# A change to a kernel

A Trainium2 kernel in raw Bass. Each change is traced through the code before it is run; then its result is given, and at the end why.

## The inputs

From the reference program:

~~~python
D_MODEL = 1024
BATCH = 1
SEQ = 512
DEPTH = 1
CHUNK = 64
QBLOCK = 128
SB_HEADS = 8
SB_HEAD_DIM = 64
SB_WIDTH = SB_HEADS * SB_HEAD_DIM
HG_HEADS = 8
HG_KDIM = 64
HG_VDIM = 64
HG_WIDTH = HG_HEADS * HG_KDIM
HG_VWIDTH = HG_HEADS * HG_VDIM
N_BRANCHES = 2
N_GROUPS = 4
EXPERTS_PER_GROUP = 4
N_EXPERTS = N_GROUPS * EXPERTS_PER_GROUP
TOP_K_INNER = 2
D_EXPERT = 512
IN_COLS = 3 * SB_WIDTH + 2 * HG_WIDTH + 2 * HG_VWIDTH + N_BRANCHES * D_MODEL
EPS = 1e-6
MEM_LEN = 256
RET_HEADS = 8
RET_DK = 64
RET_DV = 64
RET_CHUNK = 128
RET_WIDTH = RET_HEADS * RET_DV
RET_THETA_BASE = 10000.0
DIFF_HEADS = 4
DIFF_DQK = 64
DIFF_DV = 2 * DIFF_DQK
DIFF_WIDTH = DIFF_HEADS * DIFF_DV
Q_BLOCK = 128
MIX_WIDTH = RET_WIDTH + DIFF_WIDTH
RET_QK_COLS = RET_HEADS * RET_DK
DIFF_QK_COLS = DIFF_HEADS * 2 * DIFF_DQK
IN_SIZES = (RET_QK_COLS, RET_QK_COLS, RET_WIDTH, RET_WIDTH, DIFF_QK_COLS, DIFF_QK_COLS, DIFF_WIDTH)
XATTN_HEADS = 4
XATTN_DH = D_MODEL // XATTN_HEADS
def setup_inputs(seed=0):
    out = dict(first_inputs(seed))
    for name, value in second_inputs(seed + 1).items():
        if name != "x":
            out[name + "_2"] = value
    return out
def setup_inputs(seed=0):
    import zlib
    import numpy as np
    out = dict(_drawn_inputs(seed))
    spreads = {}
    factors = {'hg_norm_g': 3.816,
     'b_router_group': 3.286,
     'b_router_expert': 4.951,
     'diff_q_gain_2': 5.593,
     'diff_k_gain_2': 4.491,
     'diff_subln_2': 6.119,
     'group_scale_2': 4.301,
     'norm_x_2': 8.0,
     'norm_mem_2': 8.0,
     'xq_gain_2': 8.0,
     'xk_gain_2': 8.0,
     'norm_ffn_2': 13.956}
    for name, (base, spread) in spreads.items():
        noise = np.random.default_rng([zlib.crc32(name.encode()), seed]).standard_normal(out[name].shape)
        drawn = base * np.exp(spread * noise) if base else spread * noise
        out[name] = __import__('jax').numpy.asarray(drawn.astype(out[name].dtype))
    for name, factor in factors.items():
        out[name] = (out[name] * factor).astype(out[name].dtype)
    return out
~~~

## The kernel

This version passes the check below. Parts that the changes do not touch are left out, as marked.

~~~python
from contextlib import ExitStack
import numpy as np
import concourse.bass as bass
from concourse import mybir
F32 = mybir.dt.float32
F32R = mybir.dt.float32r
I32 = mybir.dt.int32
U8 = mybir.dt.uint8
ALU = mybir.AluOpType
ACT = mybir.ActivationFunctionType
AX = mybir.AxisListType.X
P = 128
S_LEN = 512
D = 1024
NT = 4
KT = 8
# ... lines 17 to 21 left out
KB = 256
# ... lines 23 to 30 left out
RT_STEP = 2, 5, 19, 24, 25, 26, 29
DF = 3, 1, 3, 3, 2, 3, 3, 3, 7
class Issued:
    def then_inc(self, *_):
        return self
# ... lines 36 to 40 left out
    def mark(self, name, *events, by=1):
        self.n[name] = self.n.get(name, 0) + by
        for e in events:
            assert e not in self.now, e
            self.now[e] = (name, self.n[name])
        return self.sem(name), by
    def at(self, event):
        if event is None or self.known is None:
            return None, 0
        name, value = self.known[event]
        return self.sem(name), value
    def newest(self, name):
        return self.sem(name), self.n.get(name, 0)
class Eng:
# ... lines 55 to 57 left out
    def wait_ge(self, sem, value):
        if self.e is not None and sem is not None and self.seen.get(sem.name, 0) < value:
            self.seen[sem.name] = value
            self.e.wait_ge(sem, value)
# ... lines 62 to 65 left out
    def activation(self, out, in_, f, scale=1.0, bias=0.0, accum=None):
        return self.e.activation(out, in_, f, scale=scale, bias=bias, accum_out=accum) if self.e else Issued()
    def copy(self, out, in_, scale=1.0):
        return self.e.activation(out, in_, ACT.Copy, scale=scale) if self.e else Issued()
    def tensor_copy(self, out, in_):
        return self.e.tensor_copy(out, in_) if self.e else Issued()
    def tt(self, out, a, b, op):
        return self.e.tensor_tensor(out, a, b, op) if self.e else Issued()
    def ts(self, out, a, s1, s2, op0, op1=None):
# ... lines 75 to 79 left out
    def stt(self, out, a, s, b, op0, op1):
        return self.e.scalar_tensor_tensor(out=out, in0=a, scalar=s, in1=b, op0=op0, op1=op1) if self.e else Issued()
# ... lines 82 to 134 left out
    def buf(self, use):
        return self.aps[self.place.get(use, 0) % len(self.aps)]
    def old(self, use):
        n = self.place[use] - len(self.aps)
        return ("free", self.uses[n]) if n >= 0 else None
class Banks:
    def __init__(self, banks, groups):
        self.banks, self.groups = banks, groups
# ... lines 143 to 146 left out
    def use(self, group, name):
        of = self.groups[group]
        n = of[self.next[group] % len(of)]
        self.next[group] += 1
        old = self.holder.get(n)
        self.holder[n], self.place[name] = name, n
        return self.banks[n], None if old is None else ("free", old)
    def ap(self, name):
        return self.banks[self.place.get(name, 0)]
# ... lines 156 to 196 left out
    at, where = 0, {}
# ... lines 198 to 204 left out
    at, where = 0, {}
# ... lines 206 to 224 left out
    half = 32
# ... lines 226 to 248 left out
def _build(nc, t, ctx, force_dense):
# ... lines 250 to 255 left out
    at, mark, newest = counts.at, counts.mark, counts.newest
# ... lines 257 to 260 left out
    R1, R2 = place("R1", 40, 16), place("R2", 56, 16)
    AH, AL = place("AH", 72, 16, F32R), place("AL", 88, 16, F32R)
    YH, YL = place("YH", 104, 8, F32R), place("YL", 112, 8, F32R)
# ... lines 264 to 279 left out
    smalls = sb("smalls", sn)
# ... lines 281 to 289 left out
    banks = Banks(psum, {"main": (0, 1, 2, 3), "zp": (4, 5), "tp": (6,), "op": (7,), "all": tuple(range(8))})
    rings = []
    def ring(aps, uses=()):
        rings.append(Ring(aps, uses))
        return rings[-1]
    def rest(kb, n):
        return REST[:, (kb - 104) * KB:(kb - 104 + n) * KB]
    def sc(name, j=None):
        a, n = sw[name]
        return smalls[:, a:a + n] if j is None else smalls[:, a + j:a + j + 1]
# ... lines 300 to 304 left out
    def stat(n):
        a = st_at[0]
        st_at[0] += n
        assert st_at[0] <= 3 * KB
        return st[:, a:a + n]
    def bc(ap, shape):
        return ap.to_broadcast(shape)
    def split(ap, n):
        w = ap.shape[1] // n
        return [ap[:, i * w:(i + 1) * w] for i in range(n)]
    def four(kb):
        return rest(kb, 8).rearrange("p (k n) -> p k n", k=4)
    def by4(ap):
        return ap.rearrange("p (k n) -> p k n", k=4)
    def cols(ap, j, n=P):
        return ap[:, j * n:(j + 1) * n]
# ... lines 321 to 327 stand in the diff
    taken, held = [0] * 8, [None] * 8
    expert_turns = [5, 7, 2, 0, 1, 3, 6, 4]
    class Slot:
        pass
    def plan_slot(i, src, nk, n, part):
        s = Slot()
        s.number, s.nk, s.n, s.part = len(slots), nk, n, part
        s.src = src
        s.ap, s.low = (x[i][:, 0:nk * n].rearrange("p (k n) -> p k n", k=nk) for x in (slot_mem, slot_low))
        taken[i] += 1
# ... lines 338 to 350 stand in the diff
        for half in range(2):
            src = lines[:, half * 2048:(half + 1) * 2048].rearrange("p (k n) -> p k n", k=4)
            s = plan_slot(expert_turns[sum(x.part == 1 for x in slots) % 8], src, 4, 512, 1)
            WCH.append((s, 0))
            WCH.append((s, 2))
# ... lines 356 to 362 stand in the diff
        plan_seg(f"bh{n}", t["w_branch_hg"][0], 512 * n, 1, nk=4)
    for n in range(2):
# ... lines 365 to 371 stand in the diff
            plan_expert(eg[e], KT)
            plan_expert(eu[e], KT)
        if e > 0:
# ... lines 375 to 395 stand in the diff
        s, q = CH[c]
        return s.ap[:, q, :]
    def high(c):
        return CHH[:, (c % 8) * 512:(c % 8) * 512 + CH[c][0].n]
    def low(c):
        s, q = CH[c]
        return s.low[:, q, :]
# ... lines 403 to 414 left out
        _, nk, nj, _ = SEG[name]
# ... lines 416 to 425 left out
    x3 = R1[:, :].rearrange("p (i d) -> p i d", i=NT)
    masks_f = rest(188, 4)
    hT = [on_k(x[:, :]) for x in (AH, AL)]
# ... lines 429 to 436 left out
    def norm_order(tag, nt, lag):
        out = []
        for n in range(nt + lag):
            out += [("sq", tag, n)] if n < nt else []
# ... lines 441 to 449 stand in the diff
    sbD = ring(split(rest(172, 4), 2), [("sbD", *x) for x in sb_items])
    lbw = stat(20)
    e0, e1, mx, lb, oml = (lbw[:, 4 * i:4 * i + 4] for i in range(5))
    EP = ring(split(rest(160, 4), 2), [("E", p, n) for p in range(4) for n in range(7)])
    KQ = ring(split(rest(164, 4), 2), [("K", p, n) for p in range(4) for n in range(7)])
    SCP = ring(split(rest(168, 8), 2), [("S", p) for p in range(4)])
# ... lines 456 to 459 left out
    x1 = R2[:, :].rearrange("p (i d) -> p i d", i=NT)
    tT = on_k(TT32[:, :])
    tn = R1[:, :].rearrange("p (i d) -> p i d", i=NT)
    scratch2, g2b = rest(124, 4), rest(120, 4)
    ss2, rr = stat(NT), stat(NT)
# ... lines 465 to 473 left out
    rt = rest(128, 3)
# ... lines 475 to 487 left out
    fg, sel1, sel2 = rtile(NT, 4), rtile(16, 4), rtile(16, 4)
# ... lines 489 to 494 left out
    comb = stat(64).rearrange("p (i e) -> p i e", i=NT)
    mem3 = rest(168, 8).rearrange("p (i d) -> p i d", i=2)
    kn = mem3
    mT = [on_k(x[:, :]) for x in (YH, YL)]
# ... lines 499 to 509 stand in the diff
    SG = split(rest(184, 4), 2)
    OB = split(R1[:, 0:8 * KB], 2)
    od = odram.rearrange("(s e) d -> s e d", e=NE)
    YB = [rest(136 + 4 * i, 4) for i in range(8)]
    AD = [by4(x) for x in split(place("AD", 88, 16)[:, :], 2)]
    SGD = by4(rest(168, 8))
# ... lines 516 to 523 stand in the diff
    nlam = lsum[:, 3:4]
    mixT = on_k(R1[:, :])
    dqT, dkT, dv, rqT, rkT, rv, rg = (four(k) for k in (104, 112, 136, 144, 152, 160, 168))
    w_small = rest(176, 16)
# ... lines 528 to 531 left out
    wkr = ring(wk_mem, [("rw", p, hh) for p in range(4) for hh in range(2)])
    dss, dst_, rss = stat(64), stat(32), stat(32)
    cos, sin = by4(cc("cos")), by4(cc("sin"))
# ... lines 535 to 541 stand in the diff
    wxq = ring(split(rest(168, 8), 4), [("hn", f"xq{n}", i) for n in range(2) for i in range(NT)])
    wxw = ring(split(rest(104, 16), 8))
# ... lines 544 to 552 stand in the diff
    def halves(src, k0):
        return [x[:, k0:k0 + 4, :] for x in src]
# ... lines 555 to 557 left out
    def tensor(pe):
        def turn(tag, i, src, event, frees=None, by="pe_turned", group="main"):
# ... lines 560 to 573 left out
        def seg(name, src, ready, way="", rows=False):
            c0, nk, nj, feat = SEG[name]
            bs = [banks.use("main", (way + name, j)) for j in range(nj)]
            for k, j in steps_of(name, rows):
                c = c0 + k
                hi, lo = high(c), low(c)
# ... lines 580 to 602 left out
        def all_of(tag, nt=NT):
# ... lines 604 to 780 left out
        beside = {RT_STEP[0]: lambda: turn_row(3), RT_STEP[1]: lambda: logits(3), RT_STEP[2]: ranks,
# ... lines 782 to 792 left out
        def sparse():
            def times(bs, pairs, w0, n, events):
                for x in range(n):
                    w = w0 + x
                    hi, lo = wide_high(w), wide_low(w)
# ... lines 798 to 1049 left out
        for f in range(0, FT, 4):
            drain(seg(f"fg{f}", h2, all_of("n4")))
            drain(seg(f"fu{f}", h2, all_of("n4")))
# ... lines 1053 to 1055 left out
    def scalar(act):
        def own(x):
            x.then_inc(*mark("act_own"))
            act.wait_ge(*newest("act_own"))
        next_chunk = [0]
        def split_chunks(upto, way=""):
            while next_chunk[0] <= upto < len(CH) and CH[next_chunk[0]][0].part == CH[upto][0].part:
                c = next_chunk[0]
# ... lines 1064 to 1070 stand in the diff
            while n < c + far and n + 1 < len(CH) and CH[n + 1][0].part == CH[c][0].part:
                n += 1
            return n
        def seg(name, evac=None, way="", rows=False, far=5):
# ... lines 1075 to 1083 left out
        def evac_to(name, dst, at_, event, scale=1.0, after=None):
            def evac(j):
                act.wait_ge(*at(("full", name, j)))
                act.wait_ge(*at(after))
                act.copy(dst[:, at_ + j, :], banks.ap((name, j)), scale=scale).then_inc(
                    *mark("act_evac", (event, at_ + j), ("free", (name, j))))
            return evac
        def squares(tag, n, src, ring_, ss, event):
            b = ring_.buf(("sq", tag, n))
            act.wait_ge(*at(event))
# ... lines 1094 to 1105 stand in the diff
                    squares(tag, n, rows[n], scratch, ss, ready(n))
                if n >= lag:
                    i = n - lag
                    b = scratch.buf(("cp", tag, i))
                    act.wait_ge(*at((tag, "rs", i)))
                    act.wait_ge(*at(scratch.old(("cp", tag, i))))
                    act.copy(b, rows[i], scale=r[:, i:i + 1]).then_inc(*mark("act_norm", (tag, "c", i)))
                    waiting.append(i)
# ... lines 1114 to 1123 stand in the diff
            act.wait_ge(*at(ring_.old(("hn", name, i))))
            act.activation(q[:, 0:512], src, ACT.Square).then_inc(*mark("act_norm", (name, "sq", i)))
        act.dma_start(smalls[:, :], t["smalls"]).then_inc(*mark("d_s", "smalls", by=16))
        act.dma_start(x3[:, 0, :], xd[:, 0, :]).then_inc(*mark("d_x0", ("x", 0), by=16))
        act.dma_start(ident, t["consts"][:, 0:P]).then_inc(*mark("d_id", "ident", by=16))
        for i in range(1, NT):
            act.dma_start(x3[:, i, :], xd[:, i, :]).then_inc(*mark(f"d_x{i}", ("x", i), by=16))
# ... lines 1131 to 1175 left out
        for made, event, dst in (("qc", "qh", q_hg), ("gc", "gh", g_hg)):
# ... lines 1177 to 1234 left out
        act.dma_start(bias[:, 0:4], t["b_router_group"].to_broadcast([P, 4])).then_inc(*mark("d_br", "br", by=16))
        act.dma_start(bias[:, 4:20], t["b_router_expert"].to_broadcast([P, 16])).then_inc(*mark("d_br2", "br2", by=16))
        def merged(half):
            def evac(j):
                f = 4 * half + j
                def hi():
                    act.wait_ge(*at(("mu", f)))
                    act.wait_ge(*at(("full", "gh1", 3)))
                    act.copy(mgT[0][:, f, :], sig_s[:, f, :]).then_inc(*mark("act_evac", ("mgh", f)))
                    if f == KT - 1:
                        act.wait_ge(*at(("full", "bh1", 3)))
                        act.dma_start(mem3, t["mem_2"][0].rearrange("(i p) d -> p i d", p=P)).then_inc(*mark("d_mem", "mem", by=16))
                        act.dma_start(x1, xd).then_inc(*mark("d_x2", "x again", by=16))
                act.postpone(1 + 2 * j, hi)
            return evac
        drain(act.stepping(chain(*(seg(f"bh{n}", merged(n)) for n in range(2)))))
# ... lines 1251 to 1262 stand in the diff
            n += 1
            keys_norm(n)
        def row_square(i):
            act.wait_ge(*at(("x1", i, 1)))
            act.wait_ge(*at(("rt", "sq", i - 1) if i else None))
            act.activation(scratch2, x1[:, i, :], ACT.Square, accum=ss2[:, i:i + 1]).then_inc(
                *mark("act_norm", ("rt", "sq", i)))
        def row_turned(i, half):
            act.wait_ge(*at(("tT", "t", i, half)))
            act.copy(tT[:, 4 * half:4 * half + 4, i * P:(i + 1) * P], by4(banks.ap(("tT", i, half)))).then_inc(
# ... lines 1273 to 1280 stand in the diff
        n = 0
        for _ in act.stepping(seg("wo1", rows=True)):
            i, k = divmod(n, KT)
# ... lines 1284 to 1296 stand in the diff
        def last_row():
            row_turned(3, 0)
            row_square(3)
        def group_exp():
            act.wait_ge(*at("ge_sub"))
            act.activation(ge, ge, ACT.Exp).then_inc(*mark("act_route", "ge"))
# ... lines 1303 to 1309 stand in the diff
                                    seg("xk1", far=7))):
            n += 1
            if n in beside:
                beside[n]()
        act.flush()
        def turn_x(e):
            for half in range(2):
                act.wait_ge(*at(("x", "t", e, half)))
                act.wait_ge(*at(("mu", "e", e - 2) if e > 1 else None))
                act.copy(XT[e % 2][0][:, 4 * half:4 * half + 4, :], by4(banks.ap(("x", e, half)))).then_inc(
# ... lines 1320 to 1386 left out
        def dense():
# ... lines 1388 to 1393 left out
            for i in range(NT):
                for half in range(2):
                    act.wait_ge(*at(("tD", "t", i, half)))
                    act.copy(tT[:, 4 * half:4 * half + 4, i * P:(i + 1) * P], by4(banks.ap(("tD", i, half)))).then_inc(
# ... lines 1398 to 1410 left out
        def again():
            next_chunk[0] = first
# ... lines 1413 to 1424 stand in the diff
                def rescaled():
                    act.wait_ge(*at(("row", "x", i)))
                    act.activation(spare[i], xr[:, i, :], ACT.Square, accum=ss2_[:, i:i + 1]).then_inc(
# ... lines 1428 to 1434 stand in the diff
            drain(act.stepping(seg(x, lambda i, x=x: head_squares(x, i, wp.buf(("wp", x, i)), wk))))
        def row_copy(name, dst):
            def evac(i):
# ... lines 1438 to 1441 left out
                act.copy(dst[:, i, :], banks.ap((name, i)), scale=row[:, i:i + 1]).then_inc(
# ... lines 1443 to 1470 left out
        def rk_evac(i):
            def fin():
# ... lines 1473 to 1489 left out
        def split_to(k, event):
            act.wait_ge(*at(event))
            act.wait_ge(*at(("full", "rg", 3)))
            act.copy(h2[0][:, k, :], mixT[:, k, :]).then_inc(*mark("act_evac", ("mxh", k)))
# ... lines 1494 to 1499 left out
            split_to(p, ("mix", p))
# ... lines 1501 to 1509 stand in the diff
            w, old = wxw.use(("w", h, i))
# ... lines 1511 to 1518 left out
            dst, at_ = (oT, 2 * h) if h < 2 else (halves(h2, 4), 2 * h - 4)
            for d in range(2):
# ... lines 1521 to 1523 left out
                act.copy(dst[0][:, at_ + d, :], banks.ap(("xo", h, d))).then_inc(*mark("act_xa", ("oTh", 2 * h + d)))
# ... lines 1525 to 1543 left out
        for f0 in range(0, FT, 4):
            def gate(j, f0=f0):
# ... lines 1546 to 1548 left out
                act.activation(sgp.buf(("sg", f)), banks.ap((f"fg{f0}", j)), ACT.Silu).then_inc(
                    *mark("act_evac", ("fgs", f), ("free", (f"fg{f0}", j))))
            def up(j, f0=f0):
                f = f0 + j
                act.wait_ge(*at(("fum", f)))
                act.copy(aT[0][:, f, :], sgp.buf(("sg", f))).then_inc(*mark("act_evac", ("aTh", f)))
            drain(seg(f"fg{f0}", gate))
            drain(seg(f"fu{f0}", up))
        for n in range(2):
            drain(seg(f"wd{n}"))
    def vector(dve):
        def own(x, *events):
            x.then_inc(*mark("dve_own", *events))
            dve.wait_ge(*newest("dve_own"))
        next_chunk = [0]
        def split_chunks(upto, way=""):
# ... lines 1565 to 1571 stand in the diff
            while n < c + far and n + 1 < len(CH) and CH[n + 1][0].part == CH[c][0].part:
                n += 1
            return n
        def seg(name, evac=None, way="", rows=False, far=5):
            c0, nk, nj, _ = SEG[name]
            for k, j in steps_of(name, rows):
                if not rows and j == 0 or rows and j == nj - 1:
                    split_chunks(ahead(c0 + k, far), way)
                elif rows and j == 0:
                    split_chunks(min(ahead(c0 + k, far), c0 + 7), way)
# ... lines 1582 to 1613 stand in the diff
            dve.wait_ge(*at(after))
            if by is None:
                x = dve.tensor_copy(dst, b)
# ... lines 1617 to 1620 left out
            def sums():
                q = ring_.buf(("hn", name, i))
                dve.wait_ge(*at((name, "sq", i)))
                dve.reduce(ss, q[:, 0:512].rearrange("p (h v) -> p h v", v=w), ALU.add).then_inc(
                    *mark("dve_norm", (name, "sum", i), ("free", ("hn", name, i))))
                def scale():
                    d3 = dst.rearrange("p (h v) -> p h v", v=w)
                    dve.wait_ge(*at((name, "rs", i)))
                    dve.tt(d3, d3, ss.unsqueeze(2).to_broadcast([P, nh, w]), ALU.mult).then_inc(
# ... lines 1630 to 1635 stand in the diff
        dve.tensor_copy(masks[:, :], masks_f).then_inc(*mark("dve_norm", "masks"))
# ... lines 1637 to 1643 left out
        dve.wait_ge(*at("smalls"))
        own(dve.tt(mx, sc("lb0"), sc("lb1"), ALU.max))
        dve.tt(e0, sc("lb0"), mx, ALU.subtract)
        dve.tt(e1, sc("lb1"), mx, ALU.subtract).then_inc(*mark("dve_own", "lb_sub"))
# ... lines 1648 to 1651 left out
        dve.ts(oml, lb, -1.0, 1.0, ALU.mult, ALU.add).then_inc(*mark("dve_own", "lb"))
# ... lines 1653 to 1695 left out
        def hg_level(p, n):
# ... lines 1697 to 1711 left out
            for hh in range(2):
                dst = by4(SCP.buf(("S", p))[:, hh * 512:(hh + 1) * 512])
# ... lines 1714 to 1719 left out
        def hg_end(p):
            Q, Kd, Kt, ST, sq = (work.buf((x, p)) for x in ("Q", "Kd", "Kt", "ST", "sq"))
# ... lines 1722 to 1749 left out
            ss = hg_ss[:, 8 * p:8 * p + 8]
# ... lines 1751 to 1815 left out
        for _ in dve.stepping(seg("wo0", out_evac(0))):
            n += 1
            if n == 12:
                g2 = sc("ln2").unsqueeze(2)
                for src, made, a, w in (("wr", "gwr", 0, 4), ("wr2", "gwr2", 4, 16)):
                    dve.wait_ge(*at(src))
                    dve.tt(wr[:, :, a:a + w], wr[:, :, a:a + w], g2.to_broadcast([P, KT, w]), ALU.mult).then_inc(
                        *mark("dve_route", made))
        n = 0
# ... lines 1825 to 1836 stand in the diff
                *mark("dve_norm", ("tT", "c", 3, 1), ("free", ("tT", 3, 1))))
# ... lines 1838 to 1849 left out
        def choose():
            b = banks.ap("logits")
            dve.wait_ge(*at(("logits", 3)))
            dve.wait_ge(*at("br"))
            dve.wait_ge(*at("br2"))
            for i in range(NT):
                x = dve.stt(lg[:, i, :], b[:, i * 20:(i + 1) * 20], rr[:, i:i + 1], bias, ALU.mult, ALU.add)
            own(x, ("free", "logits"))
            own(dve.reduce(gm, gl, ALU.max))
            first_of(fg, fgw, gl, gm)
# ... lines 1860 to 1868 left out
            dve.tt(both, f1, f2, ALU.add).then_inc(*mark("dve_own", "both"))
            dve.tt(ge, gl, over(gm), ALU.subtract).then_inc(*mark("dve_own", "ge_sub"))
            own(dve.tt(dm, m2, m1, ALU.subtract))
            own(dve.tt(by_group(dm), by_group(dm), fg, ALU.mult))
            dve.reduce(w2, by_group(dm), ALU.add).then_inc(*mark("dve_own", "w2_sub"))
# ... lines 1874 to 1887 left out
            dve.tensor_copy(flag_i[:, :], fl).then_inc(*mark("dve_own", "flag"))
# ... lines 1889 to 1891 left out
            dve.tensor_copy(pos_i[:, :].rearrange("p (i c) -> p i c", c=2), pf).then_inc(*mark("dve_own", "pos"))
# ... lines 1893 to 1919 left out
        def last_keys(way, step):
            for i in range(2):
                ss = xss[:, 4 + 2 * i:6 + 2 * i]
# ... lines 1923 to 1942 left out
        beside = {3: last_row, 7: choose, 21: places, 26: lambda: first_tokens(2), 27: token_weights}
# ... lines 1944 to 2015 left out
        def dense():
            for step in range(4):
                last_keys("de_", step)
            for e in range(NE + 1):
# ... lines 2020 to 2027 left out
                if e > 0:
                    for n in range(2):
                        for i in range(NT):
# ... lines 2031 to 2034 left out
                            dve.stt(xs, banks.ap(("dd", e - 1, n, i)), comb[:, i, e - 1:e], xs, ALU.mult, ALU.add).then_inc(
# ... lines 2036 to 2039 left out
        first = next_chunk[0]
# ... lines 2041 to 2055 stand in the diff
                    dve.wait_ge(*at("fgb"))
                    dve.wait_ge(*at(("n2", "t", i, 1)))
                    dve.stt(xr[:, i, :], xr[:, i, :], r1[:, i:i + 1], fgb, ALU.mult, ALU.mult).then_inc(
# ... lines 2059 to 2065 stand in the diff
        own(dve.tt(lp2, l4[:, 0:4:2, :], l4[:, 1:4:2, :], ALU.mult))
        dve.reduce(lsum[:, 0:2], lp2, ALU.add).then_inc(*mark("dve_norm", "lam_sum"))
# ... lines 2068 to 2070 left out
        dve.ts(lsum[:, 3:4], lsum[:, 2:3], -lam_init, None, ALU.add).then_inc(*mark("dve_norm", "nlam"))
        dve.stt(dgain, sc("gsc")[:, 4:8], 1.0 - lam_init, sc("subln").to_broadcast([P, 4]), ALU.mult, ALU.mult).then_inc(
# ... lines 2073 to 2075 left out
        def dn_evac(x, dst, gain, base):
            def evac(i):
                s = wp.buf(("wp", x, i))
                def turned():
                    dve.wait_ge(*at(("tp", x, i)))
                    dve.ts(dst[:, :, i * P:(i + 1) * P], by4(banks.ap(("tp", x, i))), gain, None, ALU.mult).then_inc(
# ... lines 2082 to 2136 left out
        def rq_evac(i):
            rotate("rq", i)
            def fin():
# ... lines 2140 to 2147 left out
        def rt_item(p):
            kz, ST, sq = wp.buf(("kz", p)), wp.buf(("rST", p)), wp.buf(("rsq", p))
# ... lines 2150 to 2181 left out
            ss = rss[:, 8 * p:8 * p + 8]
# ... lines 2183 to 2213 left out
        drain(rt_gen)
        for p in range(4):
# ... lines 2216 to 2225 stand in the diff
                def turned():
                    b = banks.ap(("qt", n, i))
# ... lines 2228 to 2232 left out
                    x.then_inc(*mark("dve_norm", ("qT", n, i), ("free", ("qt", n, i))))
# ... lines 2234 to 2237 left out
        def xa_item(h, i):
# ... lines 2239 to 2260 left out
            dst, at_ = (oT, 2 * h) if h < 2 else (halves(h2, 4), 2 * h - 4)
# ... lines 2262 to 2303 left out
    def gpsimd(pool):
        def rstd(r, ss, n, count, event, made, way=""):
            pool.wait_ge(*at(event))
            pool.ts(r, ss, 1.0 / count, EPS, ALU.mult, ALU.add).then_inc(*mark(way + "pool_own"))
# ... lines 2308 to 2311 left out
        def seg(name, evac=None, rows=False):
            nk = SEG[name][1]
            for k, j in steps_of(name, rows):
                if evac and k == nk - 1:
# ... lines 2316 to 2322 stand in the diff
        pool.memset(ones, 1.0).then_inc(*mark("pool_own", "ones"))
        pool.memset(seg01, 1.0).then_inc(*mark("pool_own"))
# ... lines 2325 to 2367 left out
        pool.tensor_copy(slot_no, iota_i).then_inc(*mark("pool_own", "slot_no"))
        pool.tensor_copy(token_no, ids_i[:, :].unsqueeze(2).to_broadcast([P, NT, 2])).then_inc(*mark("pool_own", "token_no"))
        pool.dma_start(tab[0:2048].rearrange("(s e) o -> s (e o)", e=NE), zer).then_inc(*mark("d_z", "tab0", by=16))
        norm_rows(NM)
# ... lines 2372 to 2383 stand in the diff
                pool.wait_ge(*at(("td", i)))
            pool.wait_ge(*at(XG.old(("xg", e))))
            rows = first_i[:, e:e + 1] if e < 3 else idx_i[:, e:e + 1]
            pool.wait_ge(*at(("first", e) if e < 3 else "idx"))
            pool.gather(XG.buf(("xg", e)), tdram, rows).then_inc(*mark(f"d_xg{e % 2}", ("xg", e), by=16))
        def k_rstd(n):
            return lambda i: head_rstd(f"xk{n}", i, xss[:, 4 * n + 2 * i:4 * n + 2 * i + 2], 2, 256)
# ... lines 2391 to 2396 stand in the diff
            for i in range(2):
                ss = xss[:, 4 + 2 * i:6 + 2 * i]
                rstd(ss, ss, 2, 256.0, (way + "xk1", "sum", i), (way + "xk1", "rs", i), way)
        def sparse():
# ... lines 2401 to 2404 left out
            for i in range(NT):
                for c in range(2):
                    n = 2 * i + c
                    pool.scatter(tab, pos_i[:, n:n + 1], ids_i[:, i:i + 1]).then_inc(*mark(f"d_sc{n}", ("sc", n), by=16))
            for n in range(8):
                pool.wait_ge(*at(("sc", n)))
# ... lines 2411 to 2449 left out
        def rt_item(p):
            yield
            ST = wp.buf(("rST", p))
# ... lines 2453 to 2575 left out
~~~

## The check

Each version is built for the chip and then run in the instruction-level simulator with its race detector on. The run must end, and the outputs must be finite and agree with the reference within bounds. A version can fail by a data race, a semaphore race, a deadlock, NaN or inf, wrong values, a read of memory that it has not written, or a refusal by the build. The simulator fills memory that was never written with NaN and refuses most reads of bytes that still belong to an earlier tile. The race detector takes semaphore waits and drains, with what follows from them, as order. Queue order serves between TensorE's matmuls and transposes, except in the row-tile case below; on another engine it does not order a compute instruction's write after an earlier compute instruction's read, whatever the distance. It also counts as data races, when nothing orders them, two engines on one PSUM bank and 32-partition quadrant, reads included; two matmuls from different row tiles of one tiling mode into one bank and quadrant; and two Pool instructions in which different Q7 cores both read or both write the same 16 partitions, the cores being counted from each operand's start partition. A wait on an engine's compute instruction covers its earlier compute instructions. Most reads of SBUF or PSUM bytes last written under another tensor's name are refused, padding included.

## Change 1, to the kernel above

~~~diff
--- before.py
+++ after.py
@@ -321,7 +321,8 @@
     tab = nc.dram_tensor("tab", (NE * S_LEN, 1), I32, kind="Internal").ap()
     tdram = nc.dram_tensor("tdram", (S_LEN, D), F32, kind="Internal").ap()
     odram = nc.dram_tensor("odram", (2048, D), F32, kind="Internal").ap()
-    slots, SEG, CH, WCH = [], {}, [], []
+    slots, SEG, CH, WCH, gain_at = [], {}, [], [], {}
+    gains = stat(KT)
     slot_kb = (0, 8, 16, 48, 144, 152, 160, 136)
     slot_mem = [place(f"slot{i}", kb, 8) for i, kb in enumerate(slot_kb)]
     slot_low = [place(f"low{i}", kb, 8, F32R) for i, kb in enumerate(slot_kb)]
@@ -338,13 +339,15 @@
         s.i, s.landed, s.former, held[i] = i, 16 * taken[i], held[i], s
         slots.append(s)
         return s
-    def plan_seg(name, w, n0, feat, n=512, nk=KT, k0=0, part=0, rows=4, turns=None):
+    def plan_seg(name, w, n0, feat, n=512, nk=KT, k0=0, part=0, rows=4, turns=None, gain=None):
         SEG[name] = (len(CH), nk, n // P if feat else rows, feat)
         for k in range(0, nk, 4):
             m = min(4, nk - k)
             src = w[(k0 + k) * P:(k0 + k + m) * P, n0:n0 + n].rearrange("(k p) n -> p k n", p=P)
             s = plan_slot(len(slots) % 3 if turns is None else turns[k // 4], src, m, n, part)
             for q in range(s.nk):
+                if gain is not None:
+                    gain_at[len(CH)] = gain[:, k + q:k + q + 1]
                 CH.append((s, q))
     def plan_expert(w, nk):
         lines = w.rearrange("(p k) n -> p (k n)", k=nk)
@@ -356,7 +359,7 @@
     w_in, w_in2 = t["w_in"][0], t["w_in_2"][0]
     for n, (name, feat) in enumerate((("q_sb", 1), ("k_sb", 1), ("v_sb", 0), ("q_hg", 1), ("f_hg", 1), ("v_hg", 0),
                                       ("g_hg", 0), ("gs0", 1), ("gs1", 1), ("gh0", 1), ("gh1", 1))):
-        plan_seg(name, w_in, 512 * n, feat)
+        plan_seg(name, w_in, 512 * n, feat, gain=sc("ln1"))
     for n in range(2):
         plan_seg(f"bs{n}", t["w_branch_sb"][0], 512 * n, 1, nk=4)
     for n in range(2):
@@ -365,7 +368,7 @@
         plan_seg(f"wo{n}", t["w_out"][0], 512 * n, 0, turns=((4, 5), (7, 2))[n])
     xkv = t["xkv_2"][0]
     for n in range(2):
-        plan_seg(f"xk{n}", xkv, 512 * n, 0, rows=2, turns=((0, 1), (6, 4))[n])
+        plan_seg(f"xk{n}", xkv, 512 * n, 0, rows=2, turns=((0, 1), (6, 4))[n], gain=sc("nmem"))
     eg, eu, ed = t["w_exp_gate"][0], t["w_exp_up"][0], t["w_exp_down"][0]
     for e in range(NE + 1):
         if e < NE:
@@ -375,21 +378,21 @@
             plan_expert(ed[e - 1], 4)
     moe_slots = [s for s in slots if s.part == 1]
     for n in range(2):
-        plan_seg(f"xv{n}", xkv, 1024 + 512 * n, 0, part=2, rows=2)
+        plan_seg(f"xv{n}", xkv, 1024 + 512 * n, 0, part=2, rows=2, gain=sc("nmem"))
     for name, n0 in (("dq", 2048), ("dk", 2560), ("dv", 3072), ("rq", 0), ("rk", 512), ("rv", 1024), ("rg", 1536)):
-        plan_seg(name, w_in2, n0, 0, part=3)
+        plan_seg(name, w_in2, n0, 0, part=3, gain=gains)
     for name, k in (("o2b", 4), ("o2a", 0)):
         for n in range(2):
             plan_seg(f"{name}{n}", t["w_out_2"][0], 512 * n, 0, nk=4, k0=k, part=3)
     for n in range(2):
-        plan_seg(f"xq{n}", t["xq_2"][0], 512 * n, 0, part=3)
+        plan_seg(f"xq{n}", t["xq_2"][0], 512 * n, 0, part=3, gain=sc("nx"))
     for name, k in (("xoa", 0), ("xob", 4)):
         for n in range(2):
             plan_seg(f"{name}{n}", t["xo_2"][0], 512 * n, 0, nk=4, k0=k, part=3)
     for f in range(0, FT, 4):
         n = min(4, FT - f) * P
-        plan_seg(f"fg{f}", t["w_gate_2"][0], f * P, 1, n=n, part=3)
-        plan_seg(f"fu{f}", t["w_up_2"][0], f * P, 1, n=n, part=3)
+        plan_seg(f"fg{f}", t["w_gate_2"][0], f * P, 1, n=n, part=3, gain=sc("nffn"))
+        plan_seg(f"fu{f}", t["w_up_2"][0], f * P, 1, n=n, part=3, gain=sc("nffn"))
     for n in range(2):
         plan_seg(f"wd{n}", t["w_down_2"][0], 512 * n, 0, nk=FT, part=3)
     def raw(c):
@@ -441,9 +444,8 @@
             out += [("cp", tag, n - lag)] if n >= lag else []
         return out
     rows2 = [(i, half) for i in range(NT) for half in range(2)]
-    scratch1 = ring(split(rest(128, 12), 3), norm_order("n1", NT, 1))
-    tmp1 = ring(split(rest(140, 12), 6), [("q", "n1", *x) for x in rows2])
-    N1 = ("n1", NT, 1, [x3[:, i, :] for i in range(NT)], scratch1, tmp1, sc("ln1"), hT, stat(NT), stat(NT))
+    scratch1 = ring(split(rest(128, 24), 6), norm_order("n1", NT, 1))
+    N1 = ("n1", NT, 1, [x3[:, i, :] for i in range(NT)], scratch1, hT, stat(NT), stat(NT))
     sb_items = [(h, i) for h in range(8) for i in range(NT)]
     sbA = ring(split(rest(160, 6), 3), [("sbA", *x) for x in sb_items])
     sbB = ring(split(rest(166, 6), 3), [("sbB", *x) for x in sb_items])
@@ -499,11 +501,11 @@
     kTm = on_k(rest(120, 8))
     v_m = rest(128, 8).rearrange("p (i d) -> p i d", i=2)
     mscr = ring(split(rest(176, 16), 4),
-                [("sq", "nm", 0), ("sq", "nm", 1), ("cp", "nm", 0), ("q", "nm", 0, 0), ("q", "nm", 0, 1),
-                 ("cp", "nm", 1), ("q", "nm", 1, 0), ("q", "nm", 1, 1)])
+                [("sq", "nm", 0), ("sq", "nm", 1), ("cp", "nm", 0), ("cp", "nm", 1)])
     khs = ring(split(rest(184, 4), 2), [("hn", f"xk{n}", i) for n in range(2) for i in range(2)])
-    NM = ("nm", 2, 2, [mem3[:, i, :] for i in range(2)], mscr, mscr, sc("nmem"), mT, stat(2), stat(2))
+    NM = ("nm", 2, 2, [mem3[:, i, :] for i in range(2)], mscr, mT, stat(2), stat(2))
     xss = stat(16)
+    scaled = split(rest(176, 8), 2)
     XG = ring(split(rest(176, 8), 2), [("xg", e) for e in range(NE)])
     XT = [[on_k(XTF[:, (2 * q + n) * 4 * KB:(2 * q + n + 1) * 4 * KB]) for q in range(2)] for n in range(2)]
     AT = [[ATF[:, (2 * q + n) * 2 * KB:(2 * q + n + 1) * 2 * KB] for q in range(2)] for n in range(2)]
@@ -516,8 +518,6 @@
     xr = x1
     h2 = hT
     fgb, lamb, lp = rest(168, 4), rest(172, 1), rest(173, 1)[:, 0:128]
-    gains = stat(KT)
-    scratch3 = ring(split(rest(176, 16), 4), [("q", "n2", *x) for x in rows2])
     spare = split(rest(152, 16), 4)
     row, ss1, r1, ss2_, r2 = (stat(NT) for _ in range(5))
     lsum, dgain = stat(4), stat(4)
@@ -535,7 +535,7 @@
     rot = rest(192, 2)
     g_chunk = const_arrays()[2]
     up = cc("upto").unsqueeze(1).to_broadcast([P, 4, P])
-    scratch4 = ring(split(rest(176, 16), 4), [("q", "n3", *x) for x in rows2] + [("sq", "n3", i) for i in range(NT)])
+    scratch4 = ring(split(rest(176, 16), 4), [("sq", "n3", i) for i in range(NT)])
     ssx, rowx, qss = stat(NT), stat(NT), stat(16)
     qTx = on_k(rest(136, 16))
     wxs = ring(split(rest(160, 8), 4), [("wx", n, i) for n in range(2) for i in range(NT)])
@@ -544,9 +544,8 @@
     xst = [stat(4) for _ in range(4)]
     oT = [by4(x[:, :]) for x in (OH, OL)]
     PT = [rest(152, 4), rest(156, 4)]
-    scratch5 = ring(split(R1[:, 0:8 * KB], 2), norm_order("n4", NT, 2))
-    tmp5 = ring(split(R1[:, 8 * KB:16 * KB], 4), [("q", "n4", *x) for x in rows2])
-    N4 = ("n4", NT, 2, [xr[:, i, :] for i in range(NT)], scratch5, tmp5, sc("nffn"), h2, stat(NT), stat(NT))
+    scratch5 = ring(split(R1[:, 0:16 * KB], 4), norm_order("n4", NT, 2))
+    N4 = ("n4", NT, 2, [xr[:, i, :] for i in range(NT)], scratch5, h2, stat(NT), stat(NT))
     aT = [x[:, :].rearrange("p (f n) -> p f n", f=FT) for x in (AFH, AFL)]
     sgp = ring(split(R1[:, 0:16 * KB], 8), [("sg", f) for f in range(FT)])
     od3 = t["out"][0].rearrange("(i p) d -> p i d", p=P)
@@ -1064,7 +1063,13 @@
                 s = CH[c][0]
                 act.wait_ge(sem(f"w_land{s.i}"), s.landed)
                 act.wait_ge(*at(done_before(c, way)))
-                act.copy(high(c), raw(c)).then_inc(*mark(way + "act_hi", (way, "hi", c)))
+                if c in gain_at:
+                    act.wait_ge(*at("smalls"))
+                    act.wait_ge(*at("gains") if s.part == 3 else (None, 0))
+                    x = act.copy(high(c), raw(c), scale=gain_at[c])
+                else:
+                    x = act.copy(high(c), raw(c))
+                x.then_inc(*mark(way + "act_hi", (way, "hi", c)))
                 next_chunk[0] += 1
         def ahead(c, far):
             n = c
@@ -1094,12 +1099,12 @@
             act.wait_ge(*at(ring_.old(("sq", tag, n))))
             act.activation(b, src, ACT.Square, accum=ss[:, n:n + 1]).then_inc(
                 *mark("act_norm", (tag, "sq", n), ("free", ("sq", tag, n))))
-        def hi_of(tag, i, half, src, dst):
-            act.wait_ge(*at((tag, "g", i, half)))
-            act.copy(dst[:, 4 * half:4 * half + 4, i * P:(i + 1) * P], by4(src[:, 0:512])).then_inc(
+        def hi_of(tag, i, half, dst):
+            act.wait_ge(*at((tag, "t", i, half)))
+            act.copy(dst[:, 4 * half:4 * half + 4, i * P:(i + 1) * P], by4(banks.ap((tag, i, half)))).then_inc(
                 *mark("act_norm", (tag, "hi", i, half)))
         def norm_turn(of, ready, late=True):
-            tag, nt, lag, rows, scratch, tmp, gain, dst, ss, r = of
+            tag, nt, lag, rows, scratch, dst, ss, r = of
             waiting = []
             for n in range(nt + lag):
                 if n < nt:
@@ -1114,10 +1119,10 @@
                     if len(waiting) > late:
                         k = waiting.pop(0)
                         for half in range(2):
-                            hi_of(tag, k, half, tmp.buf(("q", tag, k, half)), dst[0])
+                            hi_of(tag, k, half, dst[0])
             for k in waiting:
                 for half in range(2):
-                    hi_of(tag, k, half, tmp.buf(("q", tag, k, half)), dst[0])
+                    hi_of(tag, k, half, dst[0])
         def head_squares(name, i, src, ring_):
             q = ring_.buf(("hn", name, i))
             act.wait_ge(*at((name, "c", i)))
@@ -1251,12 +1256,12 @@
         def keys_norm(n):
             if n == 14:
                 for i in range(2):
-                    squares("nm", i, mem3[:, i, :], mscr, NM[8], "mem")
+                    squares("nm", i, mem3[:, i, :], mscr, NM[6], "mem")
             if n == 22:
                 for i in range(2):
                     act.wait_ge(*at(("nm", "rs", i)))
                     act.wait_ge(*at(mscr.old(("cp", "nm", i))))
-                    act.copy(mscr.buf(("cp", "nm", i)), mem3[:, i, :], scale=NM[9][:, i:i + 1]).then_inc(
+                    act.copy(mscr.buf(("cp", "nm", i)), mem3[:, i, :], scale=NM[7][:, i:i + 1]).then_inc(
                         *mark("act_norm", ("nm", "c", i)))
         n = 0
         for _ in act.stepping(seg("wo0")):
@@ -1273,8 +1278,8 @@
                 *mark("act_norm", ("tT", "c", i, half), ("free", ("tT", i, half))))
         def scaled_row(i):
             act.wait_ge(*at(("rt", "rs", i)))
-            act.copy(tn[:, i, :].rearrange("p (k q) -> p k q", k=KT), x1[:, i, :].rearrange("p (q k) -> p k q", k=KT),
-                     scale=rr[:, i:i + 1]).then_inc(*mark("act_norm", ("ts", i)))
+            act.wait_ge(*at(("tn", i - 2) if i > 1 else None))
+            act.copy(scaled[i % 2], x1[:, i, :], scale=rr[:, i:i + 1]).then_inc(*mark("act_norm", ("ts", i)))
         def store_row(i):
             act.wait_ge(*at(("tn", i)))
             act.dma_start(td3[:, i, :], tn[:, i, :]).then_inc(*mark(f"d_t{i}", ("td", i), by=16))
@@ -1284,13 +1289,13 @@
             n += 1
             if i == 0 and k in (1, 4):
                 for half in range(2):
-                    hi_of("nm", k // 3, half, mscr.buf(("q", "nm", k // 3, half)), mT[0])
+                    hi_of("nm", k // 3, half, mT[0])
             if i and k == 2:
                 row_square(i - 1)
             if i and k == 5:
                 row_turned(i - 1, 0)
                 row_turned(i - 1, 1)
-            if i and k == 7:
+            if i and k == 7 and i < 3:
                 scaled_row(i - 1)
             if i > 1 and k == 4:
                 store_row(i - 2)
@@ -1303,7 +1308,8 @@
         def second_exp():
             act.wait_ge(*at("w2_sub"))
             act.activation(w2, w2, ACT.Exp).then_inc(*mark("act_route", "w2"))
-        beside = {3: last_row, 4: lambda: store_row(2), 7: lambda: scaled_row(3), 14: lambda: store_row(3), 20: group_exp,
+        beside = {2: last_row, 4: lambda: scaled_row(2), 8: lambda: scaled_row(3), 10: lambda: store_row(2),
+                  15: lambda: store_row(3), 20: group_exp,
                   22: second_exp}
         n = 0
         for _ in act.stepping(chain(seg("xk0", lambda i: head_squares("xk0", i, kn[:, i, 0:512], khs), far=7),
@@ -1413,12 +1419,12 @@
         fork(act, dense, sparse, again)
         act.dma_start(fgb, t["final_g"].to_broadcast([P, D])).then_inc(*mark("d_fg", "fgb", by=16))
         act.dma_start(lamb, t["diff_lambda_2"].to_broadcast([P, 256])).then_inc(*mark("d_lam", "lamb", by=16))
-        def his(tag, i, ring_, dst):
+        def his(tag, i, dst):
             for half in range(2):
-                hi_of(tag, i, half, ring_.buf(("q", tag, i, half)), dst[0])
+                hi_of(tag, i, half, dst[0])
         for i in range(NT):
             if i:
-                his("n2", i - 1, scratch3, h2)
+                his("n2", i - 1, h2)
             def norm_row(i=i):
                 act.activation(spare[i], xr[:, i, :], ACT.Square, accum=ss1[:, i:i + 1]).then_inc(
                     *mark("act_norm", ("row", "sq1", i)))
@@ -1428,7 +1434,7 @@
                         *mark("act_norm", ("row", "sq2", i)))
                 act.postpone(3, rescaled)
             act.postpone(2 + 5 * i, norm_row)
-        his("n2", 3, scratch3, h2)
+        his("n2", 3, h2)
         act.wait_ge(*at("lam_sum"))
         act.activation(lsum[:, 0:2], lsum[:, 0:2], ACT.Exp).then_inc(*mark("act_norm", "lam_exp"))
         for x in ("dq", "dk"):
@@ -1501,9 +1507,9 @@
         drain(chain(seg("o2a0"), seg("o2a1")))
         for i in range(NT):
             if i:
-                his("n3", i - 1, scratch4, h2)
+                his("n3", i - 1, h2)
             act.postpone(2 + 4 * i, lambda i=i: squares("n3", i, xr[:, i, :], scratch4, ssx, ("x3", i, 1)))
-        his("n3", 3, scratch4, h2)
+        his("n3", 3, h2)
         def xa_item(h, i):
             s = xst[(4 * h + i) % 4]
             yield from pause(XA[0] + 1)
@@ -1565,7 +1571,12 @@
             while next_chunk[0] <= upto < len(CH) and CH[next_chunk[0]][0].part == CH[upto][0].part:
                 c = next_chunk[0]
                 dve.wait_ge(*at((way, "hi", c)))
-                dve.tt(low(c), raw(c), high(c).bitcast(F32), ALU.subtract).then_inc(*mark(way + "dve_lo", (way, "lo", c)))
+                if c in gain_at:
+                    dve.wait_ge(*at("smalls"))
+                    x = dve.stt(low(c), raw(c), gain_at[c], high(c).bitcast(F32), ALU.mult, ALU.subtract)
+                else:
+                    x = dve.tt(low(c), raw(c), high(c).bitcast(F32), ALU.subtract)
+                x.then_inc(*mark(way + "dve_lo", (way, "lo", c)))
                 next_chunk[0] += 1
         def ahead(c, far):
             n = c
@@ -1582,32 +1593,16 @@
                 if evac and k == nk - 1:
                     evac(j)
                 yield
-        def gain_of(tag, i, half, gain, tmp):
-            dve.wait_ge(*at((tag, "t", i, half)))
-            dve.wait_ge(*at(tmp.old(("q", tag, i, half))))
-            g = gain[:, 4 * half:4 * half + 4].unsqueeze(2).to_broadcast([P, 4, P])
-            dve.tt(by4(tmp.buf(("q", tag, i, half))[:, 0:512]), by4(banks.ap((tag, i, half))), g, ALU.mult).then_inc(
-                *mark("dve_norm", (tag, "g", i, half), ("free", (tag, i, half))))
-        def lo_of(tag, i, half, tmp, dst):
+        def lo_of(tag, i, half, dst):
             at4 = slice(4 * half, 4 * half + 4), slice(i * P, (i + 1) * P)
             dve.wait_ge(*at((tag, "hi", i, half)))
-            dve.tt(dst[1][:, at4[0], at4[1]], by4(tmp.buf(("q", tag, i, half))[:, 0:512]),
+            dve.tt(dst[1][:, at4[0], at4[1]], by4(banks.ap((tag, i, half))),
                    dst[0][:, at4[0], at4[1]].bitcast(F32), ALU.subtract).then_inc(
-                *mark("dve_norm", (tag, "lo", i, half), ("free", ("q", tag, i, half))))
-        def norm_turn(of, late=True):
-            tag, nt, lag, rows, scratch, tmp, gain, dst, ss, r = of
-            waiting = []
-            for i in range(nt):
+                *mark("dve_norm", (tag, "lo", i, half), ("free", (tag, i, half))))
+        def norm_turn(of):
+            for i in range(of[1]):
                 for half in range(2):
-                    gain_of(tag, i, half, gain, tmp)
-                waiting.append(i)
-                if len(waiting) > late:
-                    k = waiting.pop(0)
-                    for half in range(2):
-                        lo_of(tag, k, half, tmp, dst)
-            for k in waiting:
-                for half in range(2):
-                    lo_of(tag, k, half, tmp, dst)
+                    lo_of(of[0], i, half, of[5])
         def head_norm(name, i, dst, ss, nh, w, ring_, after=None, by=None):
             b = banks.ap((name, i))
             dve.wait_ge(*at(("full", name, i)))
@@ -1630,6 +1625,8 @@
                         *mark("dve_norm", (name, "n", i)))
                 dve.postpone(PD[1], scale)
             dve.postpone(PD[0], sums)
+        dve.wait_ge(*at("smalls"))
+        dve.tt(gains, sc("fin"), sc("nmix"), ALU.mult).then_inc(*mark("dve_own", "gains"))
         norm_turn(N1)
         dve.wait_ge(*at("consts"))
         dve.wait_ge(*at("masks_f"))
@@ -1825,12 +1822,9 @@
         for _ in dve.stepping(seg("wo1", out_evac(1), rows=True)):
             i, k = divmod(n, KT)
             n += 1
-            if i == 0 and k in (0, 3):
-                for half in range(2):
-                    gain_of("nm", k // 3, half, sc("nmem"), mscr)
             if i == 0 and k in (2, 5):
                 for half in range(2):
-                    lo_of("nm", k // 3, half, mscr, mT)
+                    lo_of("nm", k // 3, half, mT)
         def last_row():
             dve.wait_ge(*at(("tT", "t", 3, 1)))
             dve.tensor_copy(tT[:, 4:8, 3 * P:4 * P], by4(banks.ap(("tT", 3, 1)))).then_inc(
@@ -2041,15 +2035,12 @@
         def again():
             next_chunk[0] = first
         fork(dve, dense, sparse, again)
-        dve.wait_ge(*at("smalls"))
-        own(dve.tt(gains, sc("fin"), sc("nmix"), ALU.mult))
         def both_halves(fn, *args):
             for half in range(2):
                 fn(*args[:2], half, *args[2:])
         for i in range(NT):
-            both_halves(gain_of, "n2", i, gains, scratch3)
             if i:
-                both_halves(lo_of, "n2", i - 1, scratch3, h2)
+                both_halves(lo_of, "n2", i - 1, h2)
             def norm_row(i=i):
                 def rescale():
                     dve.wait_ge(*at(("row", "rs1", i)))
@@ -2059,7 +2050,7 @@
                         *mark("dve_norm", ("row", "x", i)))
                 dve.postpone(3, rescale)
             dve.postpone(2 + 5 * i, norm_row)
-        both_halves(lo_of, "n2", 3, scratch3, h2)
+        both_halves(lo_of, "n2", 3, h2)
         l4 = lamb.rearrange("p (a d) -> p a d", a=4)
         lp2 = lp.rearrange("p (a d) -> p a d", a=2)
         dve.wait_ge(*at("lamb"))
@@ -2216,10 +2207,7 @@
             split_to(p)
         drain(add_to_x("o2a", "x3", lambda i, n: ("x2b", i, n)))
         for i in range(NT):
-            both_halves(gain_of, "n3", i, sc("nx"), scratch4)
-            if i:
-                both_halves(lo_of, "n3", i - 1, scratch4, h2)
-        both_halves(lo_of, "n3", 3, scratch4, h2)
+            both_halves(lo_of, "n3", i, h2)
         def xq_evac(n):
             def evac(i):
                 s = wxs.buf(("wx", n, i))
@@ -2316,7 +2304,7 @@
                     evac(j)
                 yield
         def norm_rows(of):
-            tag, nt, ss, r = of[0], of[1], of[8], of[9]
+            tag, nt, ss, r = of[0], of[1], of[6], of[7]
             for i in range(nt):
                 rstd(r[:, i:i + 1], ss[:, i:i + 1], 1, 1024.0, (tag, "sq", i), (tag, "rs", i))
         pool.memset(mhalf, -0.5).then_inc(*mark("pool_own", "half"))
@@ -2372,12 +2360,13 @@
         def gained_row(i):
             pool.wait_ge(*at("g2b"))
             pool.wait_ge(*at(("ts", i)))
-            row3 = tn[:, i, :].rearrange("p (k q) -> p k q", k=KT)
-            pool.tt(row3, row3, g2b.rearrange("p (q k) -> p k q", k=KT), ALU.mult).then_inc(*mark("pool_rows", ("tn", i)))
+            pool.tt(tn[:, i, :].rearrange("p (k q) -> p k q", k=KT), scaled[i % 2].rearrange("p (q k) -> p k q", k=KT),
+                    g2b.rearrange("p (q k) -> p k q", k=KT), ALU.mult).then_inc(*mark("pool_rows", ("tn", i)))
         for i in range(NT):
             rstd(rr[:, i:i + 1], ss2[:, i:i + 1], 1, 1024.0, ("rt", "sq", i), ("rt", "rs", i))
-            if i:
+            if i in (1, 2):
                 gained_row(i - 1)
+        gained_row(2)
         gained_row(3)
         def gather(e):
             for i in range(NT):
@@ -2391,6 +2380,7 @@
         drain(pool.stepping(seg("xk0", k_rstd(0))))
         pool.flush()
         pool.wait_ge(*at(("nm", "lo", 1, 1)))
+        pool.wait_ge(*at(("tn", 3)))
         gather(0)
         gather(1)
         def last_keys(way):
~~~

### Trace

1. Hunks in order.
- Planning: `gains = stat(KT)` moves up. `gain_at` maps a chunk index to a `[P,1]` gain column. w_in gets ln1, xk and xv nmem, the seven w_in2 segments gains, xq nx, fg/fu nffn.
- `scratch1` becomes `rest(128,24)` in six; `tmp1` goes. `mscr` keeps four slots and four uses. `scaled = split(rest(176, 8), 2)` is new. `scratch3` and `tmp5` go, `scratch4` holds squares only, `scratch5` is R1 in four.
- ACT: `high(c)` is scaled; `hi_of` reads PSUM; `scaled_row` writes `scaled`; `beside` moves.
- DVE: `low(c)` by `stt`; `gain_of` removed; `lo_of` reads PSUM and frees the bank; `gains` is made first.
- Pool: `gained_row` reads `scaled`, writes `tn`; an added wait on `("tn", 3)`.

2. Algebra. Before, dst = gain × turned row and weights were plain. Now dst is the turned row and weight row (k, p) carries the gain. `gain[:, k + q:k + q + 1]` is column k+q: in the first trip k=0, q=0..3 gives columns 0..3, in the last k=4, q=3 gives column 7. The source is `"(k p) n -> p k n"`, so partition p of chunk k is row 128k+p, the row that the old `gain[:, 4*half:4*half+4]` scaled in the transpose. All gained segments have nk=8, k0=0. Consumers: hT by the eleven w_in segments; mT by xk and xv; h2 by w_in2, xq, fg/fu in turn. Each printed normalised segment is covered, and the o2, xo and wd segments correctly have none. Values agree.

3. Split arithmetic. `act.copy(high(c), raw(c), scale=gain_at[c])` rounds gain·raw; `dve.stt(low(c), raw(c), gain_at[c], high(c).bitcast(F32), ALU.mult, ALU.subtract)` gives gain·raw − high. The Trainium skill's ScalarE page allows a per-partition pointer scale; its VectorE page allows a [P,1] scalar. All operands are SBUF. Legal.

4. Who makes gains before the read? DVE waits on `smalls`, then `dve.tt(gains, ...)` with event "gains". ACT for part 3 waits `at("gains")`. DVE's own later read of gains has no direct wait, and queue order alone would not make a read after write safe (VectorE page). But DVE first waits `(way, "hi", c)`, an ACT instruction issued after ACT's wait on gains. Closed transitively. Other gains come from `smalls`, awaited by both engines.

5. ACT and DVE on one PSUM bank. `hi_of` waits `(tag, "t", i, half)` and reads the bank; `lo_of` waits `(tag, "hi", i, half)` before it reads. The bank is freed only by lo: `("free", (tag, i, half))`. PE cannot reuse it before both reads, and the two readers never overlap. `lo_of` has one PSUM input and one SBUF input, legal.

6. Do removed waits lose an order? ACT used to wait on DVE's "g" before writing dst[0]; now it waits on PE's "t". For n3, h2 held mixT pieces that DVE subtracted from, and PE's o2 products followed those. x3 follows those products, and the turn follows x3. For n4 the same holds with xo. For n1 the dst is fresh. For n2 and nm the turned row follows the preceding products or sums; the exact PE lines are left out.

7. Rings. scratch1 uses in order: sq0, sq1, cp0, sq2, cp1, sq3, cp2, cp3. With six slots, cp2 replaces sq0 and cp3 replaces sq1, both freed by ACT already. The span 128..152 is the old scratch1 plus tmp1, under the same REST name. scratch5: sq0, sq1, sq2, cp0, sq3, cp1, cp2, cp3 in four slots; cp3 replaces cp0, which needs PE turn 0. That turn waits only for cp0 and a bank, so no cycle. `sgp` later writes R1 after the fg products, which follow the turns.

8. mscr: sq0 at 176, sq1 at 180, cp0 at 184, cp1 at 188. `khs` at 184..188 is written after `(name, "c", i)` of xk0, after PE's xk0 products, after the turns of nm. Cp1 now writes 188 at wo0 step 22, earlier than the old q at 188. Printed users of 188 are `masks_f`, copied at the beginning, and `w_small` and `scratch4`, used later. No conflict is printed.

9. `scaled` against its neighbours. sq nm at 176..184 is written by ACT; Pool's rstd waits on that, and ACT waits `("nm", "rs", i)`, so scaled_row's write is ordered behind it. scaled_row(2) waits `("tn", 0)`, scaled_row(3) waits `("tn", 1)`: write after Pool's read is guarded. XG occupies the same bytes; `pool.wait_ge(*at(("tn", 3)))` comes before gather(0) and gather(1), and covers Pool's earlier reads.

10. Row schedule by hand. ACT in wo1: i=1,k=7 scaled 0; i=2,k=2 square 1, k=4 store 0, k=7 scaled 1; i=3,k=2 square 2, k=4 store 1. `i < 3` drops the old scaled 2. In xk0: step 2 square 3, 4 scaled 2, 8 scaled 3, 10 store 2, 15 store 3. Pool: rstd 0, rstd 1, row 0, rstd 2, row 1, rstd 3, row 2, row 3. Store 0 needs row 0, after rstd 1, after square 1 at k=2: issued earlier. Store 1 needs row 1, after rstd 2 and square 2: earlier. Store 2 needs rstd 3, square 3 at step 2, scaled 2 at step 4: earlier. scaled 3 needs rs 3 and tn 1: available. No cycle. All of rows 0..3 are made once.

11. Does `last_row` at step 2 instead of 3 block? It waits PE's `turn_row(3)`, at RT_STEP[0]=2. ACT has split eight chunks or so (far=7) by then, and DVE makes their lows before its own step 3. PE can reach step 2. Closed.

12. Could later freeing of nm banks deadlock? The old free came at wo1 steps 0 and 3, the new at DVE steps 2 and 5. With two or more banks: ACT hi for row 0 at k=1, DVE lo at k=2, ACT hi for row 1 at k=4, DVE lo at k=5. DVE at k=2 wants chunk c0+7, split by ACT at k=2, after its hi. That runs. With a single bank, half 1 of row 0 would need half 0's lo, which waits behind ACT's k=2: a cycle. The group chosen for the nm turns is in the omitted PE lines; the default is `group="main"` with four banks, which would hold both halves of both rows. Not decided beyond that.

13. n2, n3 and main turns: ACT does his per row in order and DVE lo per row in order; neither engine's hi waits on a later lo except by a bank free that DVE gives unconditionally. `norm_row` modifies xr only after `("n2", "t", i, 1)`. scratch4's squares now have no `old`, but wait `("x3", i, 1)`, which follows the o2a products and hence the work in `w_small`. Closed as far as printed.

14. Weighing. No certain fault stands. The riskiest new access is ACT's and DVE's shared read of a turned bank, closed by `dve.wait_ge(*at((tag, "hi", i, half)))` with the free on lo. The reuse of 176..184 is closed by the tn waits. What remains is the bank group of the nm turns, where a deadlock would need one bank. The forecast is a pass.

Verdict before the run: it passes the check (chance of passing: 75 in 100).

### Result

The version failed with a data race.

~~~text
RaceCondition: Single-core race (core 0)
READ(st_69) without proper synchronization with prior op WRITE(st_69) which is Pool instruction #113, but this READ is only synchronized with Pool instructions through #111.
Prior Instruction I-17580 :  PL TensorTensor wait:S[pool_own]>=51 out=[dt.float32@st_69_set+227:[[768, 128], [1, 1]]] in=[dt.float32@st_69_set+227:[[768, 128], [1, 1]], dt.float32@st_69_set+8:[[768, 128], [1, 1]]] op=AluOpType.pow  update:S[pool_rstd]++1
Current Instruction I-14443 : DVE TensorScalarPtr out=[dt.float32@REST_60_set+6204:[[23040, 128], [1, 20]]] in=[dt.float32@bank7_set+60:[[512, 128], [1, 20]], dt.float32@st_69_set+227:[[768, 128], [1, 1]], dt.float32@REST_60_set+7424:[[23040, 128], [1, 20]]] op0=AluOpType.mult reverse0=False op1=AluOpType.add reverse1=False apply_transpose=False is_tensor_scalar_addr=False is_scalar_tensor_tensor=True is_tensor_tensor_scan=False negate_second_output=False  update:S[dve_own]++1
~~~

## Trying a fix

DVE reads `st_69` column 227 with PSUM input at bank7+60. In `choose`, `b[:, i * 20:(i + 1) * 20]` gives 60 at i=3, so the scalar is `rr[:, 3:4]`, written by Pool #113, the `pow` of `rstd` 3. `choose` waits for logits, `br` and `br2`, never for that rstd. Before, ACT's `store_row(2)` at xk0 step 4 waited on `("tn", 2)`, which Pool issues after rstd 3, and later `("hi", c)` waits carried this to DVE before its step 7. The changed `beside` puts `scaled_row(2)` at 4 and `store_row(2)` at 10, `scaled_row(3)` at 8. Only `("tn", 1)` remains, likely #111. A repair must order rstd 3 before the read; a wait in `choose` does so whatever ACT's schedule. It covers columns 0 to 2 also. No other printed DVE read of `rr` exists.

~~~diff
--- before.py
+++ after.py
@@ -1844,4 +1844,5 @@
         def choose():
             b = banks.ap("logits")
+            dve.wait_ge(*at(("rt", "rs", 3)))
             dve.wait_ge(*at(("logits", 3)))
             dve.wait_ge(*at("br"))
~~~

The `pool_rstd` count of `("rt", "rs", 3)` is now awaited directly by the reader. Pool reaches it after row 1, whose scaled input ACT makes in wo1, and after square 3, which ACT issues at xk0 step 2; neither needs DVE's `choose`, so no cycle arises. No space is added. The remaining risk is another order that the old row schedule gave by accident, in the left-out routing or expert lines, hidden by this first race. Chance of passing: 77 in 100.

The patched version passed the check.

The run confirms that `choose` lacked an order behind rstd 3; no chip ran the patched version. The wait cures the fault and keeps the whole change. It gives up only the freedom of `choose` to start before rstd 3, which it needs anyway. That the highs carried the old order to DVE before its step 7 is inferred, since DVE's loop over `xk0` stands in left-out lines. No printed line shows another place to mend.

## Why change 1 failed

The rule comes from the check: a read on one engine needs a semaphore wait, direct or through other waits, that covers the write on another. Before the change, ACT's wait in `store_row(2)` gave that cover by accident, passed on by its chunk highs. The Trainium skill's architecture page says that engines run in parallel and synchronise only through semaphores, so a chip could read a stale `rr` and misroute row 3; not run.

The trace in hindsight. Step 10's statements hold, but it stopped short. It followed the new row schedule only for deadlock and completeness: "No cycle. All of rows 0..3 are made once." It treated the moved `store_row(2)` and `scaled_row(3)` as consumers of Pool's results, and never asked which other engine had been ordered by their waits. No step visited `choose`, although its line and its waits are printed. Setting DVE's `beside = {3: last_row, 7: choose, ...}` against ACT's new steps would have shown it.

Step 9's guard on the bytes of `scaled` answers a different hazard. Step 14's "No certain fault stands" was false for the same reason; the `nm` bank group, which it called the remaining risk, caused no deadlock in the patched version. The ring counts of steps 7 and 8 hold.

To carry over. When a change moves or delays an instruction that waits on another engine, list every later access, on the waiting engine or on a third one, that got its order only through that wait, and check that each still has an order, direct or through other waits, behind the producer.
